# A change to a kernel

A Trainium2 kernel in raw Bass. Each change is traced through the code before it is run; then its result is given, and at the end why.

## The inputs

From the reference program:

~~~python
D_MODEL = 1024
BATCH = 1
SEQ = 256
DEPTH = 2
CHUNK = 64
N_MIXERS = 2
N_CONV_LAYERS = (DEPTH + 1) // 2
N_MLA_LAYERS = DEPTH // 2
D_FF = 2816
FFN_RES_WEIGHT = 0.5
CONV_WIDTH = 31
N_HEADS = 8
QK_NOPE = 128
QK_ROPE = 64
V_HEAD = 128
Q_LORA = 512
KV_LORA = 256
ROPE_THETA = 10000.0
Q_BLOCK = 128
RMS_EPS = 1e-6
POS_OFFSET_MAX = 65536
DEPTH_2 = 1
GRID_W = 64
CTX_LEN = 256
HG_HEADS = 4
HG_DK = 128
HG_DV = 128
HG_KEY = HG_HEADS * HG_DK
HG_VAL = HG_HEADS * HG_DV
HG_CHUNK = 64
ATT_HEADS = 8
ATT_KV_HEADS = 2
ATT_HEAD_DIM = 64
ATT_GROUPS = ATT_HEADS // ATT_KV_HEADS
ATT_Q = ATT_HEADS * ATT_HEAD_DIM
ATT_KV = ATT_KV_HEADS * ATT_HEAD_DIM
ROPE_AXIS_DIM = ATT_HEAD_DIM // 2
N_EXPERTS = 16
EC_CAPACITY_FACTOR = 2
EXPERT_FF = 1024
IN_SPLITS = (HG_KEY, HG_KEY, HG_KEY, HG_VAL, HG_VAL, ATT_Q, ATT_KV, ATT_KV, D_MODEL, D_MODEL)
IN_COLS = 3 * HG_KEY + 2 * HG_VAL + ATT_Q + 2 * ATT_KV + 2 * D_MODEL
N_MOD = 6
NORM_EPS = 1e-6
_drawn_inputs = setup_inputs
def setup_inputs(seed=0):
    out = dict(first_inputs(seed))
    for name, value in second_inputs(seed + 1).items():
        if name != "x":
            out[name + "_2"] = value
    return out
def setup_inputs(seed=0):
    import zlib
    import numpy as np
    out = dict(_drawn_inputs(seed))
    spreads = {}
    factors = {'ffn_norm1': 4.048,
     'mix_norm': 3.57,
     'ffn_norm2': 4.658,
     'conv_norm': 3.602,
     'mla_q_norm': 8.0,
     'mla_kv_norm': 8.0,
     'ctx_2': 4.542,
     'b_mod_2': 3.941,
     'norm2_g_2': 3.02,
     'hg_norm_g_2': 4.694,
     'q_norm_g_2': 8.0,
     'k_norm_g_2': 8.0}
    for name, (base, spread) in spreads.items():
        noise = np.random.default_rng([zlib.crc32(name.encode()), seed]).standard_normal(out[name].shape)
        drawn = base * np.exp(spread * noise) if base else spread * noise
        out[name] = __import__('jax').numpy.asarray(drawn.astype(out[name].dtype))
    for name, factor in factors.items():
        out[name] = (out[name] * factor).astype(out[name].dtype)
    return out
~~~

## The kernel

This version passes the check below. Parts that the changes do not touch are left out, as marked.

~~~python
from contextlib import ExitStack
import numpy as np
import concourse.bass as bass
from concourse import mybir
F32 = mybir.dt.float32
F32R = mybir.dt.float32r
I32 = mybir.dt.int32
U8 = mybir.dt.uint8
BF16 = mybir.dt.bfloat16
ALU = mybir.AluOpType
ACT = mybir.ActivationFunctionType
AX_X = mybir.AxisListType.X
# ... lines 13 to 15 left out
T = 256
# ... lines 17 to 39 left out
STREAM = [("ffn0", 33), ("pw1", 8), ("mod_conv", 10), ("pw2", 4), ("mod_gap", 2), ("ffn1", 33), ("ffn2", 33),
          ("mod_mla", 2), ("mla_a", 4), ("mod_latent", 2), ("uq", 4), ("ukv", 2), ("mod_rope", 2), ("mla_o", 4),
          ("ffn3", 33), ("mod_final", 2), ("w_in", 25), ("branch", 4), ("w_out", 4), ("experts", 12 * EXPERTS)]
FIRST = {}
_at = 0
for _name, _n in STREAM:
    FIRST[_name] = _at
# ... lines 47 to 52 left out
SPLIT = ("ffn0", "pw1", "pw2", "ffn1", "ffn2", "ffn3")
# ... lines 54 to 61 left out
X_PIECES = {"ffn0": 4, "pw1": 4, "pw2": 4, "ffn1": 4, "ffn2": 4, "mla": 4, "mla_q": 1, "mla_kv": 1, "ffn3": 4}
# ... lines 63 to 67 left out
SQ_BEFORE = {name: sum(SQ_PIECES[m] for m in NORMS[:i]) for i, name in enumerate(NORMS)}
# ... lines 69 to 81 left out
MLA_PREVIOUS = {("mla_a", 2): ("mla_a", 0), ("mla_a", 3): ("mla_a", 1), ("uq", 2): ("uq", 0), ("uq", 3): ("uq", 1),
# ... lines 83 to 98 left out
def constant_table():
# ... lines 100 to 132 left out
    at = 0
    for name, a in parts.items():
        CONST[name] = (at, at + a.shape[1])
        at += a.shape[1]
# ... lines 137 to 149 left out
def build(nc, x, positions, ffn_norm1, ffn1_w1, ffn1_w3, ffn1_w2, mix_norm, ffn_norm2, ffn2_w1, ffn2_w3, ffn2_w2,
# ... lines 151 to 162 left out
    with ExitStack() as ctx:
# ... lines 164 to 166 left out
        def sem(name):
            if name not in sems:
                sems[name] = ctx.enter_context(nc.semaphore(name))
            return sems[name]
# ... lines 171 to 179 left out
        squares = sb("squares", [P, KD, 2 * T])
# ... lines 181 to 231 left out
        class Region:
            def __init__(self):
                self.at = 0
            def take(self, *shape, rows=P):
                n = int(np.prod(shape))
                view = arena[0:rows, self.at:self.at + n]
                self.at += n
                assert self.at <= ARENA, self.at
# ... lines 240 to 262 left out
        def tap_room(j):
            if j in (2, 3):
                room = arena[:, ARENA - 2048 + 1024 * (j - 2):ARENA - 2048 + 1024 * (j - 1)]
            elif j in (4, 5):
                return squares[:, 4 * (j - 4):4 * (j - 4) + 4, T:2 * T]
# ... lines 268 to 272 left out
        assert max(r0.at, r1.at) <= LOW
# ... lines 274 to 321 left out
        gates_at = r3.at
# ... lines 323 to 345 left out
        decay = squares[:, :, :].rearrange("p k t -> p (k t)").rearrange("p (r d h t) -> p r d h t", r=2, d=2, h=HG_HEADS)
# ... lines 347 to 383 left out
        squares_flat = squares[:, :, :].rearrange("p k t -> p (k t)")
# ... lines 385 to 442 left out
        def _(sp):
# ... lines 444 to 479 left out
                    wait_free(sp, n, more)
                    src = w.rearrange("(k p) (s c) -> s p k c", p=P, c=FF_CHUNK)[bass.ds(c, 1)]
                    sp.dma_start(slot(n).rearrange("p (k c) -> p k c", k=KD),
                                 src.rearrange("o p k c -> p (o k) c")).then_inc(slot_full[PLACE[n]], 16)
                def down(n, c, more):
                    wait_free(sp, n, more)
                    src = w2.rearrange("(s k p) c -> s p k c", p=P, k=2)[bass.ds(c, 1)]
                    sp.dma_start(slot(n).rearrange("p (k c) -> p k c", k=2),
                                 src.rearrange("o p k c -> p (o k) c")).then_inc(slot_full[PLACE[n]], 16)
                if f == 0:
                    for half, arrived in ((0, sem("first_half_in")), (1, slot_full[PLACE[n0]])):
                        c = slice(P * half, P * half + P)
                        sp.dma_start(slot(n0).rearrange("p (k c) -> p k c", k=KD)[:, :, c],
                                     w1.rearrange("(k p) c -> p k c", p=P)[:, :, c]).then_inc(arrived, 16)
                else:
                    up(n0, w1, 0, 0)
                up(n0 + 1, w3, 0, 0)
                if f == 0:
                    sp.dma_start(consts[:, P:], constants[:, P:]).then_inc(sem("consts_in"), 16)
                first = 2 if f == 0 else 0
                for c in range(first):
                    n = n0 + 2 + 3 * c
                    up(n, w1, c + 1, 0)
                    if n == SLOTS - 1:
                        small_inputs()
                    up(n + 1, w3, c + 1, 0)
                    down(n + 2, c, 0)
                with sp.Fori(0, (FF_STEPS - 1 - first) // 2) as i:
                    for j in range(first, first + 2):
                        n = n0 + 2 + 3 * j
                        up(n, w1, 2 * i + (1 + j), 6 * i)
                        up(n + 1, w3, 2 * i + (1 + j), 6 * i)
                        down(n + 2, 2 * i + j, 6 * i)
                down(n0 + 32, FF_STEPS - 1, 0)
            ffn(0)
            for j in range(KD):
                cols(FIRST["pw1"] + j, conv_w_pw1[0], D * (j % 2) + 256 * (j // 2), 256, KD)
            def mod_chunk(c):
                for half in range(2):
                    n = MOD_SLOT[c] + half
                    load(n, w_mod_2[0].rearrange("(k p) c -> p k c", p=P)[:, 4 * half:4 * half + 4, 512 * c:512 * c + 512],
                         slot(n).rearrange("p (k c) -> p k c", k=4))
            def keep_pair(p):
                sp.wait_ge(sem("glu_ready"), p + 1)
                for g in range(4):
                    sp.dma_start(kept[p - 1][:, :, g, :], conv_pair(p)[32 * g:32 * g + 32, :, :]
                                 ).then_inc(sem("pair_kept"), 16)
            def shift_pair(p):
                sp.wait_ge(sem("pair_kept"), 4 * 16 * p)
                for first in range(4):
                    sp.dma_start(shifted[p][32 * first:32 * first + 32].rearrange("p a g t -> p (a g) t"),
                                 kept[p - 1].rearrange("c a g t -> c (a g) t")[:, :, first:first + WIDE]
                                 ).then_inc(sem(f"pair_shifted_{p}"), 16)
            mod_chunk(0)
# ... lines 534 to 541 stand in the diff
            shift_pair(3)
            mod_chunk(4)
            for j in range(4):
                cols(FIRST["pw2"] + j, conv_w_pw2[0], 256 * j, 256, KD)
            mod_chunk(5)
            ffn(1)
            ffn(2)
            mod_chunk(6)
            for j in range(4):
                cols(FIRST["mla_a"] + j, mla_w_a[0], 256 * j, 256 if j < 3 else ROPE, KD)
            mod_chunk(7)
            for j in range(4):
                cols(FIRST["uq"] + j, mla_w_uq[0].rearrange("c h d -> c (h d)"), 384 * j, 384, 4)
            for j in range(2):
                cols(FIRST["ukv"] + j, mla_w_ukv[0].rearrange("c h d -> c (h d)"), 1024 * j, 1024, 2)
            mod_chunk(8)
            for j in range(4):
                cols(FIRST["mla_o"] + j, mla_w_o[0], 256 * j, 256, KD)
            ffn(3)
            mod_chunk(9)
            for j in range(21):
                cols(w_in_slot(j), w_in_2[0], 256 * j, 256, KD)
                if j == 17:
                    mod_chunk(10)
                if j == 18:
                    mod_chunk(11)
            def branch_load(j):
                cols(FIRST["branch"] + j, (w_branch_a_2, w_branch_b_2)[j // 2][0], 512 * (j % 2), 512, 4)
            exp_tiles = [w[0].rearrange("e (j p k) c -> j e p (k c)", p=P, k=4)[j]
                         for w in (w_exp_gate_2, w_exp_up_2, w_exp_down_2) for j in range(2)]
            def tile_load(i):
                src = exp_tiles[i % 12 // 2][i // 12][:, i % 2 * SLOT:i % 2 * SLOT + SLOT]
                sp.dma_start(tiles[i % TILES], src).then_inc(tile_full(i), 16)
            def pair_load(i):
                sp.dma_start(pairs[i % TILES // 2], exp_tiles[i % 12 // 2][i // 12]).then_inc(tile_full(i), 16)
            def w_out_load(j):
                cols(FIRST["w_out"] + j, w_out_2[0], 256 * j, 256, KD)
            branch_load(0)
            branch_load(1)
            branch_load(2)
            sp.wait_ge(sem("att_ready"), 1)
            sp.wait_ge(sem("hg_normed"), 1)
            for i in (0, 1, 2, 3, 5, 20, 8):
                tile_load(i)
            branch_load(3)
            for i in (12, 13):
                tile_load(i)
            w_out_load(0)
            for i in (4, 6, 7):
                tile_load(i)
            w_out_load(1)
            tile_load(9)
            w_out_load(2)
            w_out_load(3)
# ... lines 596 to 624 left out
        def _(pe):
# ... lines 626 to 656 left out
            def sum_squares(m, k_tiles, n, bank, first=0, weights=None, at=0):
                per = k_tiles // SQ_PIECES[m]
                for i in range(k_tiles):
                    if i % per == 0:
                        pe.wait_ge(sem("squares_ready"), SQ_BEFORE[m] + i // per + 1)
                    w = ones[:, 0:P] if weights is None else weights[:, i:i + 1].to_broadcast([P, P])
                    last = mm(ps[:, bank, 0:n], w, squares[:, first + i, at:at + n],
# ... lines 664 to 669 left out
            def ffn(f):
                n0 = FIRST[f"ffn{f}"]
                steps = FF_STEPS * f
                def norm_sums():
                    pe.wait_ge(sem("squares_added"), f + 1 + f // 3)
                    for k in range(2):
                        last = mm(ps[:, 7, 0:T], ones[:, 0:P], squares[:, k, 0:T], start=(k == 0), stop=(k == 1))
# ... lines 677 to 734 left out
            def first_product(n, bank, name):
                if name == "pw1":
# ... lines 737 to 748 left out
            def added_sums(count, bank, at=0):
                pe.wait_ge(sem("conv_added"), count)
                for k in range(2):
                    last = mm(ps[:, bank, 0:T], ones[:, 0:P], squares[:, k, at:at + T], start=(k == 0), stop=(k == 1))
                last.then_inc(sem("sumsq_ready"), 1)
# ... lines 754 to 776 left out
            for j in range(KD):
                n = FIRST["pw1"] + j
                if j >= 4 and j % 2 == 0:
                    pe.wait_ge(sem("root_applied"), j // 2 - 1)
                if j == 0:
                    first_product(n, j % 4, "pw1")
                else:
                    split_product(n, j % 4, between=(lambda: added_sums(1, 4)) if j == 1 else None)
            def mod_product(c, cond, bank):
                for half in range(2):
                    n = MOD_SLOT[c] + half
                    wait_full(pe, n)
                    for j in range(4):
                        last = mm(ps[32 * j:32 * j + 32, bank, :], cond[:, 4 * half + j, :],
                                  slot(n)[:, 512 * j:512 * j + 512], start=(half == 0), stop=(half == 1))
                    done(last)
            def turn_mod(c, rows, bank, column):
                pe.wait_ge(sem("mod_copied"), c + 1)
                for b in range(4):
                    last = mm(ps[:, bank, column + 2 * b:column + 2 * b + 2], rows[:, c % 2, P * b:P * b + P],
                              const("cond_sel"), start=True, stop=True)
                last.then_inc(sem("mod_turned"), 1)
            def taps(pair):
                pe.wait_ge(sem(f"pair_shifted_{pair}"), 4 * 16)
                for a in range(2):
                    j = 2 * pair + a
                    pe.wait_ge(sem("taps_spread"), j - 1)
                    for m in range(8):
                        for g in range(4):
                            last = mm(ps[32 * g:32 * g + 32, PAIR_BANK[pair], a * T:a * T + T],
                                      tap_room(j)[:, g, 32 * m:32 * m + 32], shifted[pair][:, a, g, 4 * m:4 * m + T],
                                      start=(m == 0), stop=(m == 7))
                last.then_inc(sem("pe_mark"), 1)
            def early_mod(c):
                if c >= 2:
                    pe.wait_ge(sem("mod_copied"), c - 1)
                mod_product(c, cond_pad, 5 + c % 2)
                if c >= 1:
                    turn_mod(c - 1, mod_rows, 4, T + 8 * (c - 1))
            pe.wait_ge(sem("cond_ready"), 1)
            early_mod(0)
            taps(1)
            early_mod(1)
            pe.wait_ge(sem("root_applied"), KD // 2)
            taps(2)
            early_mod(2)
            pe.wait_ge(sem("taps_copied"), 2)
            pe.wait_ge(sem("ctx_in"), 16)
            for k in range(KD):
                for t in range(TT):
                    last = pe.transpose(ps[:, k // 2, (k % 2) * T + t * P:(k % 2) * T + t * P + P],
                                        tok[:, t, k * P:k * P + P], ident)
            last.then_inc(sem("pe_mark"), 1)
            taps(3)
# ... lines 831 to 842 stand in the diff
                else:
                    split_product(FIRST["pw2"] + j, j)
                if j == 1:
                    pe.wait_ge(sem("std_ready"), NORM["context"])
                    turn_mod(MOD_EARLY - 1, mod_rows, 4, T + 8 * (MOD_EARLY - 1))
            pe.wait_ge(sem("mod_ready"), 2)
            mod_product(5, cond_pad, 5)
            ffn(1)
            ffn(2)
            def wait_part(name, j, o):
                pe.wait_ge(sem("w_rest_ready"), MLA_BEFORE[name, j] + o + 1)
            def mla_norm_sums():
                pe.wait_ge(sem("squares_added"), 4)
                for k in range(2):
                    last = mm(ps[:, 4, 0:T], ones[:, 0:P], squares[:, k, 0:T], start=(k == 0), stop=(k == 1))
                last.then_inc(sem("sumsq_ready"), 1)
            mod_product(6, cond_late, 5)
            for j in range(3):
                hi, lo = mla_room("mla_a", j), mla_place("mla_a", j, ring_r)
                for o in range(2):
                    wait_part("mla_a", j, o)
                    c = slice(o * P, o * P + P)
                    for k in range(KD):
                        if j == 0 and o == 0 and k % 2 == 0:
                            wait_x("mla", k // 2 + 1)
                        for w, part in ((hi, 0), (hi, 1), (lo, 0)):
                            last = mm(ps[:, j, o * T:o * T + T], w[:, k, c], mla_x[:, part, k, :],
                                      start=(k == 0 and w is hi and part == 0), stop=(k == KD - 1 and w is lo))
                    if j == 1 and o == 0:
                        mla_norm_sums()
                    if j == 2 and o == 0:
                        sum_squares("mla_q", 4, T, 4)
                done(last)
                if j == 0:
                    turn_mod(5, mod_rows_late, 7, 0)
                    turn_mod(6, mod_rows_late, 7, 8)
            wait_part("mla_a", 3, 0)
            hi, lo = mla_hi("mla_a", 3, 0), mla_place("mla_a", 3, ring_r)
            for k in range(KD):
                for w, part in ((hi, 0), (hi, 1), (lo, 0)):
                    last = mm(ps[:, 3, 0:T], w[:, k].rearrange("p a c -> p (a c)"), mla_x[:, part, k, :],
                              start=(k == 0 and w is hi and part == 0), stop=(k == KD - 1 and w is lo))
            done(last)
            mod_product(7, cond_late, 5)
            pe.wait_ge(sem("mod_taken"), 1)
            sum_squares("mla_kv", 2, T, 7, 4)
            pe.wait_ge(sem("xn_ready"), XN["mla_q"])
            wait_x("mla_q")
            for j in range(4):
                n = FIRST["uq"] + j
                wait_part("uq", j, 0)
                if j >= 2:
                    pe.wait_ge(sem("uq_taken"), j - 1)
                b = 0 if j % 2 == 0 else 5
# ... lines 897 to 1063 left out
            for step in range(EARLY):
# ... lines 1065 to 1067 left out
                if step == 2:
                    pe.wait_ge(sem("squares_added"), 6)
                    for k in range(2):
                        last = mm(ps[:, 6, 0:T], ones[:, 0:P], squares[:, k, 0:T], start=(k == 0), stop=(k == 1))
# ... lines 1072 to 1231 left out
            for a in range(2):
                pe.wait_ge(sem("squares_ready"), SQ_ALL + 4 + a)
# ... lines 1234 to 1355 left out
        def _(act):
            fn = act.activation
            act.wait_ge(sem("gains_ready"), 1)
            def square(src, first, n):
                k_tiles = src.shape[1]
                fn(squares[:, first:first + k_tiles, 0:n], src, ACT.Square).then_inc(sem("squares_ready"), 1)
            def square_pieces(before):
                fn(small[:, 28:29], eps_col[:, 0:1], ACT.Sqrt)
                for piece in range(4):
                    act.wait_ge(sem("h_updated"), before + piece + 1)
# ... lines 1366 to 1378 left out
            def split_hi_slot(n, columns=True):
                for o in range(2):
                    split_hi(n, o, columns)
# ... lines 1382 to 1386 left out
            def start_products(n0, gain, updates, norm, bank):
                if n0 not in (FIRST["ffn0"], FIRST["ffn1"]):
                    split_hi_slot(n0)
                if n0 == FIRST["ffn1"]:
                    wait_done(act, FIRST["pw2"] + 3)
# ... lines 1392 to 1402 left out
                    src = x_banks[:, k, :] if n0 == FIRST["ffn0"] else h[:, k, :]
                    ins = fn(x_split[:, 0, k, :], src, ACT.Copy, scale=gain[:, k:k + 1])
                    if k % 2 == 1:
                        ins.then_inc(sem("x_hi"), 1)
                if n0 == FIRST["ffn0"]:
                    wait_full(act, n0)
                    split_hi(n0, 1)
                split_hi(n0 + 1, 0)
                if n0 == FIRST["ffn0"]:
                    act.wait_ge(sem("h_loaded"), 4)
                square(h[:, :, :], 0, T)
                split_hi(n0 + 1, 1)
                if n0 == FIRST["ffn1"]:
                    mod_copy(5, mod_rows_late, 5)
                if n0 != FIRST["pw1"]:
                    split_hi(n0 + 2, 0)
                root(norm, bank, D)
            def ffn(f, gain):
                n0 = FIRST[f"ffn{f}"]
                steps = FF_STEPS * f
                start_products(n0, gain, UPDATES[f], f"ffn{f}", 7)
                def gate(c, more):
                    act.wait_ge(sem("gate_scaled"), steps + c + 1 + more)
                    fn(silu_gate[:, c % 2, :], silu_gate[:, c % 2, :], ACT.Silu).then_inc(sem("silu_ready"), 1)
                def hidden_hi(c, more):
                    act.wait_ge(sem("hidden_ready"), steps + c + 1 + more)
                    fn(hid_split[:, c % 2, 0, :, :], hidden[:, c % 2, :, :], ACT.Copy).then_inc(sem("hid_hi"), 1)
                def chunk(j, i, last=False):
                    n = n0 + 2 + 3 * j
                    split_hi(n, 1, True, 12 * i, 16 * i)
                    hidden_hi(j, 2 * i)
                    for s in (1, 2):
                        for o in range(2):
                            split_hi(n + s, o, s < 2, 12 * i, 16 * i)
                    split_hi(n + 3, 0, not last, 12 * i, 16 * i)
                    gate(1 + j, 2 * i)
                gate(0, 0)
                with act.Fori(0, FF_STEPS // 2 - 1) as i:
                    chunk(0, i)
                    chunk(1, i)
                chunk(FF_STEPS - 3, 0)
                chunk(FF_STEPS - 2, 0, last=True)
                split_hi(n0 + 32, 1, columns=False)
                hidden_hi(FF_STEPS - 1, 0)
            def gains(name, layer):
                return vec_a[:, ROWS_A[name] + KD * layer:ROWS_A[name] + KD * layer + KD]
            def shift(m, c, half, row=0):
                for k in range(KD):
                    if k % 2 == 0:
                        act.wait_ge(sem("piece_normed"), NORM_PIECES[m] + k // 2 + 1)
                    o = xn[:, k, half * T:half * T + T]
                    ins = fn(o, o, ACT.Identity, bias=mod[:, row + k, c:c + 1])
                    if k % 2 == 1:
# ... lines 1456 to 1465 stand in the diff
                n = 8 if first < 3 else 7
                for g in range(4):
                    fn(w_tap[32 * first:32 * first + 32, :, g, 0:n],
                              rows[32 * g:32 * g + 32, :, first:first + 4 * n - 3:4], ACT.Copy)
            for i in range(KD // 2):
                if 0 < i < KD // 2 - 1:
                    split_hi_slot(FIRST["pw1"] + 2 * i + 2)
                    split_hi_slot(FIRST["pw1"] + 2 * i + 3)
                act.wait_ge(sem("glu_gate_scaled"), i + 1)
                fn(glu_sig[:, i % 2, :], glu_sig[:, i % 2, :], ACT.Sigmoid).then_inc(sem("glu_sig_ready"), 1)
            def take_taps(pair):
                act.wait_ge(sem("pe_mark"), PE_MARK[f"taps_summed_{pair}"])
                fn(conv_acc[:, 2 * pair:2 * pair + 2, :], ps[:, PAIR_BANK[pair], :].rearrange("p (a t) -> p a t", t=T),
                   ACT.Copy).then_inc(sem("taps_copied"), 1)
            def square_pair(pair):
                if pair > 0:
                    act.wait_ge(sem("taps_copied"), pair)
                square(conv_acc[:, 2 * pair:2 * pair + 2, :], 2 * pair, T)
            mod_copy(0, mod_rows, 5)
            fn(small[:, 28:29], eps_col[:, 0:1], ACT.Sqrt)
            take_taps(1)
            square_pair(1)
            mod_copy(1, mod_rows, 6)
            take_taps(2)
            square_pair(2)
            mod_copy(2, mod_rows, 5)
            act.wait_ge(sem("conv_done"), 2)
            square_pair(0)
            act.wait_ge(sem("pe_mark"), PE_MARK["ctx_turned"])
# ... lines 1495 to 1505 stand in the diff
                fn(x_split[:, 0, 2 * g:2 * g + 2, :], x_g, ACT.Silu)
                fn(x_g, x_g, ACT.Silu).then_inc(sem("x_hi"), 1)
            mod_copy(4, mod_rows, 5)
            root("context", 4, D, region=T)
            split_hi_slot(FIRST["pw2"] + 1)
            split_hi_slot(FIRST["pw2"] + 2)
            split_hi_slot(FIRST["pw2"] + 3)
            act.wait_ge(sem("floor_logits"), 1)
            fn(lb_tmp[:, 0:2], lb_tmp[:, 0:2], ACT.Exp).then_inc(sem("floor_exp"), 1)
            split_hi_slot(FIRST["ffn1"])
            shift("context", 1, 0)
            fn(cond_late, cond_pad, ACT.Copy)
            ffn(1, gains("ffn_norm2", 0))
            ffn(2, gains("ffn_norm1", 1))
            def mla_weights(name, j, parts=(0, 1)):
                if 0 in parts:
                    if (name, j) in MLA_PREVIOUS:
                        before, i = MLA_PREVIOUS[name, j]
                        wait_done(act, FIRST[before] + i)
                    wait_full(act, FIRST[name] + j)
                for o in parts:
                    if o < MLA_PARTS[name, j]:
                        fn(mla_hi(name, j, o), mla_part(mla_place(name, j, ring), name, j, o), ACT.Copy
                           ).then_inc(sem("w_hi_ready"), 1)
            mla_weights("mla_a", 0)
            fn(small[:, 28:29], eps_col[:, 0:1], ACT.Sqrt)
            for k in range(KD):
                if k % 2 == 0:
                    act.wait_ge(sem("h_updated"), 4 * 3 + k // 2 + 1)
                ins = fn(mla_x[:, 0, k, :], h[:, k, :], ACT.Copy, scale=gains("mix_norm", 1)[:, k:k + 1])
                if k % 2 == 1:
                    ins.then_inc(sem("x_hi"), 1)
            square(h[:, :, :], 0, T)
            mod_copy(6, mod_rows_late, 5)
            mla_weights("mla_a", 1)
            mla_weights("mla_a", 2)
            root("mla", 4, D)
            act.wait_ge(sem("root_applied"), KD // 2 + 1)
            square(latent[:, 0:4, :], 0, T)
            mla_weights("mla_a", 3)
            mla_weights("uq", 0)
            root("mla_q", 4, Q_LORA, region=T)
            act.wait_ge(sem("xn_ready"), XN["mla_q"])
            fn(lat_hi[:, 0:4, :], latent_n[:, 0:4, :], ACT.Copy).then_inc(sem("x_hi"), 1)
            act.wait_ge(sem("root_applied"), KD // 2 + 2)
            square(latent[:, 4:6, :], 4, T)
            mla_weights("uq", 1)
            root("mla_kv", 7, KV_LORA)
            act.wait_ge(sem("xn_ready"), XN["mla_kv"])
            fn(lat_hi[:, 4:6, :], latent_n[:, 4:6, :], ACT.Copy).then_inc(sem("x_hi"), 1)
            mod_copy(7, mod_rows_late, 5)
            mla_weights("ukv", 0)
            def take_queries(j):
# ... lines 1559 to 1739 left out
            for piece in range(3):
                act.wait_ge(sem("h_updated"), 4 * 6 + piece + 1)
                fn(h_sq[:, piece, :, :], h[:, 2 * piece:2 * piece + 2, :], ACT.Square).then_inc(sem("squares_ready"), 1)
            for a in range(2):
                act.wait_ge(sem("h_updated"), 4 * 7 + a)
                fn(h_sq[:, 3, a, :], h[:, KD - 2 + a, :], ACT.Square).then_inc(sem("squares_ready"), 1)
# ... lines 1746 to 1799 left out
        def _(dve):
# ... lines 1801 to 1834 left out
            def add_squares(own):
                step(dve.tensor_tensor(own[:, 0:4], own[:, 0:4], own[:, 4:8], ALU.add))
                settle()
                dve.tensor_tensor(own[:, 0:2], own[:, 0:2], own[:, 2:4], ALU.add).then_inc(sem("conv_added"), 1)
            def split_lo(n, o, columns=True, more_halves=0):
                dve.wait_ge(sem("half_hi"), HALF[n] + o + 1 + more_halves)
                if o == 1 and n >= 1 and n - 1 not in HALF:
                    dve.wait_ge(slot_free, n)
                ins = dve.tensor_tensor(half_part(n, o, 1), half_slot(n, o, columns), half_part(n, o, 0).bitcast(F32),
                                        ALU.subtract)
                ins.then_inc(sem("half_split") if o == 0 else slot_free, 1)
            def split_lo_slot(n, columns=True):
                for o in range(2):
                    split_lo(n, o, columns)
# ... lines 1849 to 1879 left out
            def ffn(f, after_slot=None, after=None, rows=x_split):
                n0 = FIRST[f"ffn{f}"]
                done = FF_STEPS * f
                split_lo(n0 + 1, 0)
                dve.wait_ge(sem("squares_ready"), SQ_BEFORE[f"ffn{f}"] + 1)
                step(dve.tensor_tensor(squares[:, 0:4, 0:T], squares[:, 0:4, 0:T], squares[:, 4:8, 0:T], ALU.add))
                settle()
                dve.tensor_tensor(squares[:, 0:2, 0:T], squares[:, 0:2, 0:T], squares[:, 2:4, 0:T], ALU.add
                                  ).then_inc(sem("squares_added"), 1)
                split_lo(n0 + 1, 1)
                split_lo(n0 + 2, 0)
# ... lines 1891 to 1895 left out
                    wait_done(dve, n, more_halves)
                    scaled(c, silu_gate[:, c % 2, :].rearrange("p (k t) -> p k t", t=T), 4
                           ).then_inc(sem("gate_scaled"), 1)
                def combine(n, c, more_halves, more):
                    wait_done(dve, n, more_halves)
                    scaled(c, hidden[:, c % 2, :, :], 6).then_inc(sem("up_scaled"), 1)
                    dve.wait_ge(sem("up_scaled"), done + c + 1 + more)
                    dve.wait_ge(sem("silu_ready"), done + c + 1 + more)
                    flat = hidden[:, c % 2, :, :].rearrange("p k t -> p (k t)")
                    dve.tensor_tensor(flat, silu_gate[:, c % 2, :], flat, ALU.mult).then_inc(sem("hidden_ready"), 1)
                    dve.wait_ge(sem("hid_hi"), done + c + 1 + more)
                    dve.tensor_tensor(hid_split[:, c % 2, 1, :, :], hidden[:, c % 2, :, :],
                                      hid_split[:, c % 2, 0, :, :].bitcast(F32), ALU.subtract
                                      ).then_inc(sem("hid_split_ready"), 1)
                def chunk(j, i, last=False):
                    n = n0 + 2 + 3 * j
                    split_lo(n, 1, True, 12 * i)
                    combine(n - 1 - (j > 0), j, 12 * i, 2 * i)
                    for s in (1, 2):
                        for o in range(2):
                            split_lo(n + s, o, s < 2, 12 * i)
                    split_lo(n + 3, 0, not last, 12 * i)
                    gate(n, 1 + j, 12 * i, 2 * i)
                gate(n0, 0, 0, 0)
                with dve.Fori(0, FF_STEPS // 2 - 1) as i:
                    chunk(0, i)
                    chunk(1, i)
                chunk(FF_STEPS - 3, 0)
                chunk(FF_STEPS - 2, 0, last=True)
                split_lo(n0 + 32, 1, columns=False)
                combine(n0 + 30, FF_STEPS - 1, 0, 0)
                if after_slot == FIRST["mla_a"]:
                    mla_weights("mla_a", 0)
                elif after_slot is not None:
                    split_lo_slot(after_slot)
                update(0.5, after, f=f, rows=rows)
            dve.wait_ge(sem("gains_ready"), 1)
            for piece in range(4):
                if piece == 2:
                    split_lo(FIRST["ffn0"], 0)
                dve.wait_ge(sem("x_hi"), X_BEFORE["ffn0"] + piece + 1)
                for k in (2 * piece, 2 * piece + 1):
                    ins = dve.scalar_tensor_tensor(x_split[:, 1, k, :], x_banks[:, k, :], gains("ffn_norm1", 0)[:, k:k + 1],
                                                   x_split[:, 0, k, :].bitcast(F32), ALU.mult, ALU.subtract)
                ins.then_inc(sem("x_split_ready"), 1)
            split_lo(FIRST["ffn0"], 1)
            for piece in range(4):
                dve.tensor_copy(h[:, 2 * piece:2 * piece + 2, :], x_banks[:, 2 * piece:2 * piece + 2, :]
                                ).then_inc(sem("h_loaded"), 1)
            ffn(0, after_slot=FIRST["pw1"], after=("pw1", gains("mix_norm", 0)))
            dve.wait_ge(sem("h_updated"), 4 * 1)
            split_lo(FIRST["pw1"] + 1, 0)
            dve.wait_ge(sem("squares_ready"), SQ_BEFORE["conv_in"] + 1)
# ... lines 1949 to 1954 stand in the diff
            dve.tensor_copy(w_dw_room[:, 0:2 * CONV_W], ps[:, 6, 0:2 * CONV_W]
                            ).then_inc(sem("vectors_ready"), 1)
            dve.wait_ge(sem("small_in"), 16 * 7)
            step(dve.tensor_copy(mask[:, :, :], mask_in))
# ... lines 1959 to 1965 stand in the diff
                wait_done(dve, FIRST["pw1"] + 2 * pair + 1)
                scale = rstd[:, 0:T].unsqueeze(1).to_broadcast([P, 2, T])
                dve.tensor_tensor(glu_sig[:, pair % 2, :].rearrange("p (a t) -> p a t", t=T),
                                  ps[:, (2 * pair + 1) % 4, :].rearrange("p (a t) -> p a t", t=T), scale, ALU.mult
                                  ).then_inc(sem("glu_gate_scaled"), 1)
                if pair == 3:
                    dve.wait_ge(sem("pair_kept"), 4 * 16)
                dve.tensor_tensor(conv_pair(pair)[:, :, PAD:PAD + T],
                                  ps[:, (2 * pair) % 4, :].rearrange("p (a t) -> p a t", t=T), scale, ALU.mult
                                  ).then_inc(sem("root_applied"), 1)
            def glu(pair):
                dve.wait_ge(sem("root_applied"), pair + 1)
                dve.wait_ge(sem("glu_sig_ready"), pair + 1)
                u = conv_pair(pair)[:, :, PAD:PAD + T]
                dve.tensor_tensor(u, u, glu_sig[:, pair % 2, :].rearrange("p (a t) -> p a t", t=T), ALU.mult
                                  ).then_inc(sem("glu_ready"), 1)
            def spread_taps(j):
                if j == 2:
                    dve.wait_ge(sem("consts_in"), 16)
                    dve.wait_ge(sem("glu_sig_ready"), 1)
                dve.tensor_tensor(tap_room(j).rearrange("p g (m c) -> p g m c", c=32),
                                  const("quad").unsqueeze(1).unsqueeze(1).to_broadcast([P, 4, 8, 32]),
                                  w_tap[:, j - 2].unsqueeze(3).to_broadcast([P, 4, 8, 32]), ALU.mult
                                  ).then_inc(sem("taps_spread"), 1)
            def taps(*runs):
                for i in range(max(last - first for j, first, last in runs)):
                    for j, first, last in runs:
                        w = first + i
                        if w >= last:
                            continue
                        u, acc = conv_pair(0)[:, j, w:w + T], conv_acc[:, j, :]
                        if w == 0:
                            dve.wait_ge(sem("vectors_ready"), 1)
                            dve.wait_ge(sem("glu_ready"), j // 2 + 1)
                            settle()
                            step(dve.tensor_scalar(acc, u, w_dw[:, j, 0:1], None, ALU.mult))
                            tap_done[j] = steps[0]
                            continue
                        dve.wait_ge(sem("dve_step"), tap_done[j])
                        ins = dve.scalar_tensor_tensor(acc, u, w_dw[:, j, w:w + 1], acc, ALU.mult, ALU.add)
                        if w < CONV_W - 1:
                            step(ins)
                            tap_done[j] = steps[0]
                        else:
                            ins.then_inc(sem("conv_done"), 1)
            glu_scale(0)
            split_lo_slot(FIRST["pw1"] + 4)
            glu(0)
            taps((0, 0, 4), (1, 0, 4))
            split_lo_slot(FIRST["pw1"] + 5)
            glu_scale(1)
            taps((0, 4, 6), (1, 4, 6))
            glu(1)
            spread_taps(2)
            spread_taps(3)
            split_lo_slot(FIRST["pw1"] + 6)
            glu_scale(2)
            split_lo(FIRST["pw1"] + 7, 0)
            glu(2)
            split_lo(FIRST["pw1"] + 7, 1)
            spread_taps(4)
            spread_taps(5)
            taps((0, 6, 10), (1, 6, 10))
            glu_scale(3)
            taps((0, 10, 11), (1, 10, 11))
            glu(3)
            spread_taps(6)
            spread_taps(7)
            taps((0, 11, CONV_W), (1, 11, CONV_W))
            before = SQ_BEFORE["conv_out"]
            dve.wait_ge(sem("squares_ready"), before + 3)
            step(dve.tensor_tensor(squares[:, 2:4, 0:T], squares[:, 2:4, 0:T], squares[:, 4:6, 0:T], ALU.add))
# ... lines 2038 to 2057 stand in the diff
            root("context", T)
            split_lo_slot(FIRST["pw2"] + 2)
            split_lo_slot(FIRST["pw2"] + 3)
            r = ROWS_B["hg_lb_logits_2"]
            lg = vec_b[:, r:r + 16].rearrange("p (d l h) -> p l d h", d=2, l=2)
            a, b, m = (lb_tmp[:, i] for i in range(3))
            step(dve.tensor_tensor(m, lg[:, 0], lg[:, 1], ALU.max))
            settle()
            step(dve.tensor_tensor(row_gain, gains("final_norm"), gains("final_norm"), ALU.mult))
            step(dve.tensor_tensor(a, lg[:, 0], m, ALU.subtract))
            dve.tensor_tensor(b, lg[:, 1], m, ALU.subtract).then_inc(sem("floor_logits"), 1)
            dve.wait_ge(sem("floor_exp"), 1)
            step(dve.tensor_tensor(m, a, b, ALU.add))
            settle()
            step(dve.reciprocal(m, m))
            settle()
            step(dve.tensor_tensor(floor[:, 0], a, m, ALU.mult))
            settle()
            step(dve.tensor_scalar(floor[:, 1], floor[:, 0], -1.0, 1.0, ALU.mult, ALU.add))
            def mod_take(first, n, bank, column):
                dve.wait_ge(sem("mod_turned"), first + n)
                row = ROWS_B["b_mod_2"] + 4 * first
                return dve.tensor_tensor(mod[:, 4 * first:4 * (first + n), :],
                                         ps[:, bank, column:column + 8 * n].rearrange("p (f c) -> p f c", c=2),
                                         vec_b[:, row:row + 4 * n].unsqueeze(2).to_broadcast([P, 4 * n, 2]), ALU.add)
            def mod_gain(i, first, c, g):
                return dve.scalar_tensor_tensor(gain_mod[:, i, :], mod[:, first:first + KD, c], 1.0,
                                                vec_b[:, ROWS_B[g]:ROWS_B[g] + KD], ALU.add, ALU.mult)
            step(mod_take(0, MOD_EARLY, 4, T))
            settle()
            for c in range(2):
                mod_gain(c, KD, c, "norm1_g_2").then_inc(sem("mod_ready"), 1)
            dve.wait_ge(sem("mod_ready"), 2)
            dve.wait_ge(sem("ctx_copied"), 1)
            normed("context", xn[:, :, 0:T], xn[:, :, 0:T], gain_mod[:, 1, :], region=T, rooted=True)
            split_lo(FIRST["ffn1"], 0)
            update(1.0, ("ffn1", gains("ffn_norm2", 0)), FIRST["pw2"], los_last=True)
            split_lo(FIRST["ffn1"], 1)
            ffn(1, after_slot=FIRST["ffn2"], after=("ffn2", gains("ffn_norm1", 1)))
            ffn(2, after_slot=FIRST["mla_a"], after=("mla", gains("mix_norm", 1)), rows=mla_x)
            step(dve.tensor_tensor(gain_mod[:, 0, :], gain_mod[:, 0, :], gains("final_norm"), ALU.mult))
            settle()
            dve.tensor_scalar(row_gain, row_gain, EPS, None, ALU.add).then_inc(sem("row_gain_ready"), 1)
            mla_weights("mla_a", 1)
            dve.wait_ge(sem("squares_ready"), SQ_BEFORE["mla"] + 1)
            step(dve.tensor_tensor(squares[:, 0:4, 0:T], squares[:, 0:4, 0:T], squares[:, 4:8, 0:T], ALU.add))
            settle()
            dve.tensor_tensor(squares[:, 0:2, 0:T], squares[:, 0:2, 0:T], squares[:, 2:4, 0:T], ALU.add
                              ).then_inc(sem("squares_added"), 1)
            mla_weights("mla_a", 2)
            mod_take(5, 2, 7, 0).then_inc(sem("mod_taken"), 1)
            root("mla")
            latent_ps = banks(0, 3).rearrange("p (k t) -> p k t", t=T)
            def scaled_rows(dst, src, tiles, slot_):
# ... lines 2112 to 2205 left out
            split_lo(FIRST["ffn3"], 0)
            update(1.0, ("ffn3", gains("ffn_norm2", 1)), FIRST["mla_o"])
            split_lo(FIRST["ffn3"], 1)
# ... lines 2209 to 2235 left out
            own = squares[:, :, 0:T]
# ... lines 2237 to 2409 left out
            for k in range(KD):
# ... lines 2411 to 2416 left out
                if k == 5:
                    dve.wait_ge(sem("squares_ready"), SQ_ALL + 2)
                    step(dve.tensor_tensor(h_sq[:, 0, :, :], h_sq[:, 0, :, :], h_sq[:, 1, :, :], ALU.add))
                    settle()
                    dve.wait_ge(sem("squares_ready"), SQ_ALL + 3)
# ... lines 2422 to 2511 left out
~~~

## The check

Each version is built for the chip and then run in the instruction-level simulator with its race detector on. The run must end, and the outputs must be finite and agree with the reference within bounds. A version can fail by a data race, a semaphore race, a deadlock, NaN or inf, wrong values, a read of memory that it has not written, or a refusal by the build. The simulator fills memory that was never written with NaN and refuses most reads of bytes that still belong to an earlier tile.

## Change 1, to the kernel above

~~~diff
--- before.py
+++ after.py
@@ -534,8 +534,8 @@
             mod_chunk(1)
             keep_pair(1)
             shift_pair(1)
+            keep_pair(2)
             mod_chunk(2)
-            keep_pair(2)
             shift_pair(2)
             keep_pair(3)
             mod_chunk(3)
@@ -831,12 +831,12 @@
             pe.wait_ge(sem("mod_copied"), 2)
             mod_product(3, cond_pad, 6)
             pe.wait_ge(sem("taps_copied"), 3)
-            added_sums(2, 7)
+            added_sums(3, 7)
             turn_mod(2, mod_rows, 4, T + 16)
             pe.wait_ge(sem("mod_copied"), 3)
             mod_product(4, cond_pad, 5)
             turn_mod(3, mod_rows, 4, T + 24)
-            added_sums(3, 4, at=T)
+            added_sums(2, 4, at=T)
             for j in range(4):
                 if j == 0:
                     first_product(FIRST["pw2"], 0, "pw2")
@@ -1456,10 +1456,10 @@
                         ins.then_inc(sem("modulated"), 1)
             ffn(0, gains("ffn_norm1", 0))
             start_products(FIRST["pw1"], gains("mix_norm", 0), 1, "conv_in", 4)
+            split_hi_slot(FIRST["pw1"] + 2)
             act.wait_ge(sem("vectors_ready"), 1)
             fn(cond_pad[:, :, 0:2], vec_b[:, 0:2 * KD].rearrange("p (c k) -> p k c", c=2), ACT.Silu
                ).then_inc(sem("cond_ready"), 1)
-            split_hi_slot(FIRST["pw1"] + 2)
             split_hi_slot(FIRST["pw1"] + 3)
             rows = ps[:, 6, 2 * CONV_W:KD * CONV_W].rearrange("p (k w) -> p k w", w=CONV_W)
             for first in range(4):
@@ -1495,11 +1495,11 @@
             ctx_rows = banks(0, 4).rearrange("p (k t) -> p k t", t=T)
             fn(xn[:, :, 0:T], ctx_rows, ACT.Copy).then_inc(sem("ctx_copied"), 1)
             fn(squares[:, :, T:2 * T], ctx_rows, ACT.Square).then_inc(sem("squares_ready"), 1)
+            split_hi_slot(FIRST["pw2"])
             take_taps(3)
             square_pair(3)
             root("conv_out", 7, D)
             mod_copy(3, mod_rows, 6)
-            split_hi_slot(FIRST["pw2"])
             for g in range(4):
                 act.wait_ge(sem("piece_normed"), NORM_PIECES["conv_out"] + g + 1)
                 x_g = x_in[:, 2 * g:2 * g + 2, :]
@@ -1949,6 +1949,7 @@
             add_squares(squares[:, :, 0:T])
             split_lo(FIRST["pw1"] + 1, 1)
             root("conv_in")
+            split_lo_slot(FIRST["pw1"] + 2)
             dve.wait_ge(sem("pe_mark"), PE_MARK["rows_turned"])
             step(dve.tensor_copy(vec_b[:, :], ps[:, 5, 0:N_ROWS_B]))
             step(dve.tensor_copy(vec_a[:, ROWS_FIRST:N_ROWS_A], ps[:, 5, N_ROWS_B + ROWS_FIRST:N_ROWS_B + N_ROWS_A]))
@@ -1959,7 +1960,6 @@
             settle()
             step(dve.memset(conv_in[:, :, 0:PAD], 0.0))
             step(dve.memset(conv_in[:, :, PAD + T:PAD + T + 1], 0.0))
-            split_lo_slot(FIRST["pw1"] + 2)
             split_lo_slot(FIRST["pw1"] + 3)
             tap_done = {}
             def glu_scale(pair):
@@ -2038,20 +2038,19 @@
             settle()
             step(dve.tensor_tensor(squares[:, 0:2, 0:T], squares[:, 0:2, 0:T], squares[:, 2:4, 0:T], ALU.add))
             settle()
+            dve.wait_ge(sem("squares_ready"), before + 4)
+            add_squares(squares[:, :, T:2 * T])
+            split_lo_slot(FIRST["pw2"])
             dve.wait_ge(sem("squares_ready"), before + 5)
             dve.tensor_tensor(squares[:, 0:2, 0:T], squares[:, 0:2, 0:T], squares[:, 6:8, 0:T], ALU.add
                               ).then_inc(sem("conv_added"), 1)
-            add_squares(squares[:, :, T:2 * T])
-            split_lo(FIRST["pw2"], 0)
             root("conv_out")
             for g in range(4):
                 for k in (2 * g, 2 * g + 1):
                     ins = dve.scalar_tensor_tensor(x_in[:, k, :], conv_acc[:, k, :], gains("conv_norm")[:, k:k + 1],
                                                    rstd[:, 0:T], ALU.mult, ALU.mult)
                 ins.then_inc(sem("piece_normed"), 1)
-                if g == 0:
-                    split_lo(FIRST["pw2"], 1)
-                else:
+                if g > 0:
                     x_lo("pw2", g - 1)
             x_lo("pw2", 3)
             split_lo_slot(FIRST["pw2"] + 1)
~~~

### Trace

1. The hunks, in order.
 - SP queue: `keep_pair(2)` moves ahead of `mod_chunk(2)` (kept[1], `pair_kept`, `glu_ready`).
 - PE: `added_sums(3, 7)` becomes first and `added_sums(2, 4, at=T)` second (`conv_added`, banks 7 and 4).
 - ACT: `split_hi_slot(pw1+2)` moves ahead of the `vectors_ready` wait.
 - ACT: `split_hi_slot(pw2)` moves ahead of `take_taps(3)`.
 - DVE: `split_lo_slot(pw1+2)` moves ahead of the `rows_turned` wait.
 - DVE: the context `add_squares` and both halves of `split_lo(pw2)` move ahead of the `before + 5` wait and the last conv_out addition. The `g == 0` split is gone.

2. SP. `keep_pair(2)` waits `glu_ready` >= 3. Could pair 2 need mod chunk 2? `glu(2)` follows `glu_scale(2)`, which waits for product pw1+5. PE runs all eight pw1 products before `early_mod(0)`, and their loads precede `mod_chunk(0)`. It does not need chunk 2. Could the extra `pair_kept` increments meet a wait for 64 early? `shift_pair(1)` waits for 64 on SP itself before `keep_pair(2)` is issued, so all four DMAs of pair 1 have their full 16. The DVE wait for 64 in `glu_scale(3)` therefore still means pair 1. Closed by `sp.wait_ge(sem("pair_kept"), 4 * 16 * p)`.

3. PE sums against DVE counts. conv_in's `add_squares` gives `conv_added` = 1. The new DVE order gives 2 at the end of the context `add_squares`, on columns T:2T, and 3 at `squares[:, 0:2, 0:T] += squares[:, 6:8, 0:T]`. PE's first sum waits for 3 and reads 0:T into bank 7; its second waits for 2 and reads T:2T into bank 4. Labels and data match, and `sumsq_ready` still rises for conv_out first. No value is mixed up here.

4. `squares_ready`. ACT posts pairs 1, 2, 0 (`before + 3`), then the context square (`before + 4`), then pair 3 (`before + 5`). DVE's waits of 4 for the context and 5 for conv_out match. The context square overwrites tap_room(4) and tap_room(5); ACT waits `ctx_turned`, which PE posts after `taps(2)`. Closed.

5. The pw1+2 moves. ACT and DVE both take the slot after pw1+1, in unchanged slot order. In `split_lo`, n - 1 = 34 belongs to pw1, a SPLIT section, so the `slot_free` wait is skipped if HALF holds pw1. The wait inside `split_hi` on its half's former reader is in left-out lines. Nothing printed on PE before product pw1+2 waits for `cond_ready`. No fault shown.

6. ACT's early `split_hi_slot(pw2)`. FIRST by the STREAM counts: ffn0 0, pw1 33, mod_conv 41, pw2 51. SP loads slot 51 after `mod_chunk(4)`, which takes slots 49 and 50. Does that load need something that follows `take_taps(3)`? The test `n == SLOTS - 1` is met at n = 2 or 5; with SLOTS = 6, load 51 reuses the place of 45, read by `mod_product(2)` in `early_mod(2)`, before `taps(3)`. SLOTS itself is left out, but this appears to close.

7. DVE's early `split_lo_slot(FIRST["pw2"])`, n = 51. For o = 1 the code says `if o == 1 and n >= 1 and n - 1 not in HALF: dve.wait_ge(slot_free, n)`. Slot 50 is a mod_conv slot, and `SPLIT` has no mod section, so the wait is `slot_free` >= 51. That count stands for slots 0 to 50 all released, one increment per slot; DVE itself adds the one for slot 51 afterwards. The releases of 49 and 50 come from `done(last)` in `mod_product(4, cond_pad, 5)`. The bodies of `done` and HALF are left out, but `mod_product` is the reader of these slots and `done(last)` stands once per half.

8. Where is `mod_product(4)` on PE? The order is `mod_product(3)`, wait `taps_copied` 3, `added_sums(3, 7)`, `turn_mod(2)`, wait `mod_copied` 3, `mod_product(4)`. `added_sums(3, 7)` begins with `pe.wait_ge(sem("conv_added"), 3)`. By then `slot_free` can be at most 49.

9. Who posts the third `conv_added`? Only the DVE addition after `dve.wait_ge(sem("squares_ready"), before + 5)`, which stands after `split_lo_slot(FIRST["pw2"])`. DVE waits for `slot_free` 51 with `conv_added` at 2; PE waits for `conv_added` 3 with slots 49 and 50 unreleased. Each queue's wait stands ahead of the instruction the other needs. This is a cycle.

10. Did the old order avoid it? There DVE posted 2 and 3 before touching pw2. The half with the `slot_free` wait ran at g == 0, after `root("conv_out")`, while PE needed only 2 to go on to `mod_product(4)`. The removed `split_lo(FIRST["pw2"], 1)` at g == 0 was what kept that wait late.

11. Ranking. The circular wait in steps 7 to 9 does not depend on timing. No earlier race or wrong read appears in the printed lines. The forecast is that the run stops with PE at `conv_added` 3 and DVE at `slot_free` 51. The remaining doubt is the unseen contents of HALF and `done`.

Verdict before the run: it deadlocks (chance of passing: 5 in 100).

### Result

The version deadlocked.

~~~text
DeadlockException: Deadlock detected!
simulate(): machine quiescent with 42 timeline(s) still parked — deadlock:
  core 0 I-10215: parked on SemWait { wait: SyncWait { sync_type: semaphore, id: 106, ant_name: Some("slot_free"), wait_mode: sem_ge_imm, wait_value: Some(51), wait_reg: None }, receive_overhead_ns: 7 }
  core 0 I-11669: parked on SemWait { wait: SyncWait { sync_type: semaphore, id: 96, ant_name: Some("barrier_Pool_Activation_PE_DVE_SP_gather"), wait_mode: sem_ge_imm, wait_value: Some(4), wait_reg: None }, receive_overhead_ns: 8 }
[cut]
~~~

## Trying a fix

Steps 7 to 9 found it: the message's `slot_free` 51 at I-10215 is the second-half wait of `split_lo_slot(FIRST["pw2"])`. PE's `conv_added` 3 wait falls in the cut text. Posting 3 before that half opens the cycle and keeps PE's new order; the first half may stay early.

~~~diff
--- before.py
+++ after.py
@@ -2041,8 +2041,9 @@
             dve.wait_ge(sem("squares_ready"), before + 4)
             add_squares(squares[:, :, T:2 * T])
-            split_lo_slot(FIRST["pw2"])
+            split_lo(FIRST["pw2"], 0)
             dve.wait_ge(sem("squares_ready"), before + 5)
             dve.tensor_tensor(squares[:, 0:2, 0:T], squares[:, 0:2, 0:T], squares[:, 6:8, 0:T], ALU.add
                               ).then_inc(sem("conv_added"), 1)
+            split_lo(FIRST["pw2"], 1)
             root("conv_out")
             for g in range(4):
~~~

DVE posts `conv_added` 3 without `slot_free` 51. PE then passes `added_sums(3, 7)` and reaches `mod_product(4, cond_pad, 5)`, whose other printed wait, `mod_copied` 3, is met by ACT before `take_taps(3)`. Slots 49 and 50 are released and the second half runs before `root("conv_out")`. No count changes. The risk is a hidden fault of the early `split_hi_slot` calls: the body of `split_hi` is left out. Chance of passing: 85 in 100.

The patched version passed the check.

The run confirms that no deadlock is left; the patched version was not run on a chip. The patch cures the fault. It gives up the second half's place ahead of the last conv_out addition. Mending PE's order, with `mod_product(4, cond_pad, 5)` and its wait ahead of `added_sums(3, 7)`, is another place, untried. That PE's wait "falls in the cut text" is inferred, and so is that I-10215 is the second-half wait: the printed lines name no queue for it. `mod_copied` is not the one "other printed wait": `wait_full(pe, n)` is printed too.

## Why change 1 failed

A queue does not pass its own unmet wait, so an increment that stands behind the wait cannot help to meet it. The code's order shows this, and the message agrees. Before the change, both later `conv_added` increments stood ahead of every pw2 split on DVE, which let PE go on to release the mod slots. A chip (not run) would hang too: the Trainium skill's page "Debugging Trainium Hangs" lists unsatisfiable semaphore waits as a cause.

The trace in hindsight. The forecast of a deadlock was right, and steps 7 to 9 decided it. Step 7 rested on the left-out `HALF` and `done`; the printed wait matches the guarded one in semaphore and value. Step 6 guessed `SLOTS` and a reuse of places; the patched version keeps ACT's early `split_hi_slot(FIRST["pw2"])` and passes, so this move alone does not stop the simulator. Step 5 left open the waits inside `split_hi`; the patched version keeps those moves as well. The PE half of step 11 stays an inference from the code.

To carry over. When work that holds a wait is moved ahead of an increment on the same queue, find the instructions that give the counts the wait needs, and see whether any of them stands, directly or through another queue, behind a wait that needs that increment. For a weight split, check the waits of each half, and for a cumulative slot wait the readers of all the slots counted.
